# A change to a kernel

A Trainium2 kernel in raw Bass. Each change is traced through the code before it is run; then its result is given, and at the end why.

## The inputs

From the reference program:

~~~python
D_MODEL = 2048
BATCH = 1
SEQ = 256
DEPTH = 2
CHUNK = 64
N_MIXERS = 2
N_RET_LAYERS = (DEPTH + 1) // 2
N_SSD_LAYERS = DEPTH // 2
RMS_EPS = 1e-6
RET_HEAD_DK = 256
RET_HEADS = D_MODEL // RET_HEAD_DK
RET_QK = RET_HEADS * RET_HEAD_DK
RET_HEAD_DV = 2 * RET_HEAD_DK
RET_V = RET_HEADS * RET_HEAD_DV
RET_IN = 2 * RET_QK + 2 * RET_V
ROPE_BASE = 10000.0
GN_EPS = 1e-5
SSD_EXPAND = 2
SSD_D_INNER = SSD_EXPAND * D_MODEL
SSD_HEADDIM = 64
SSD_HEADS = SSD_D_INNER // SSD_HEADDIM
SSD_GROUPS = 8
SSD_HEADS_PER_GROUP = SSD_HEADS // SSD_GROUPS
SSD_STATE = 128
SSD_CONV_W = 4
SSD_CONV_DIM = SSD_D_INNER + 2 * SSD_GROUPS * SSD_STATE
SSD_IN = SSD_D_INNER + SSD_CONV_DIM + SSD_HEADS
SSD_NORM_GROUPS = SSD_GROUPS
D_FF = 4 * D_MODEL
kernel_name = "hybrid_retention_ssd_sandwich_trunk"
_drawn_inputs = setup_inputs
def setup_inputs(seed: int = 0) -> dict:
    key = jax.random.key(seed)
    ks = jax.random.split(key, 20)
    f32 = jnp.float32
    def nrm(k, shape, scale):
        return jax.random.normal(k, shape, f32) * scale
    def gain(k, shape):
        return 1.0 + 0.05 * jax.random.normal(k, shape, f32)
    x = jax.random.normal(ks[0], (BATCH, SEQ, D_MODEL), f32)
    norm_mix_pre = gain(ks[1], (DEPTH, D_MODEL))
    norm_mix_post = gain(ks[2], (DEPTH, D_MODEL))
    norm_ffn_pre = gain(ks[3], (DEPTH, D_MODEL))
    norm_ffn_post = gain(ks[4], (DEPTH, D_MODEL))
    ret_w_in = nrm(ks[5], (N_RET_LAYERS, D_MODEL, RET_IN), D_MODEL ** -0.5)
    ret_gn_w = gain(ks[6], (N_RET_LAYERS, RET_V))
    ret_w_out = nrm(ks[7], (N_RET_LAYERS, RET_V, D_MODEL), RET_V ** -0.5)
    ssd_w_in = nrm(ks[8], (N_SSD_LAYERS, D_MODEL, SSD_IN), D_MODEL ** -0.5)
    ssd_conv_w = nrm(ks[9], (N_SSD_LAYERS, SSD_CONV_W, SSD_CONV_DIM), SSD_CONV_W ** -0.5)
    ssd_conv_b = nrm(ks[10], (N_SSD_LAYERS, SSD_CONV_DIM), 0.02)
    dt0 = jnp.exp(jax.random.uniform(ks[11], (N_SSD_LAYERS, SSD_HEADS), f32,
                                     math.log(1e-3), math.log(1e-1)))
    ssd_dt_bias = dt0 + jnp.log(-jnp.expm1(-dt0))
    ssd_a_log = jnp.log(jax.random.uniform(ks[12], (N_SSD_LAYERS, SSD_HEADS), f32, 1.0, 16.0))
    ssd_d = gain(ks[13], (N_SSD_LAYERS, SSD_HEADS))
    ssd_norm_w = gain(ks[14], (N_SSD_LAYERS, SSD_D_INNER))
    ssd_w_out = nrm(ks[15], (N_SSD_LAYERS, SSD_D_INNER, D_MODEL), SSD_D_INNER ** -0.5)
    mlp_w_up = nrm(ks[16], (DEPTH, D_MODEL, D_FF), D_MODEL ** -0.5)
    mlp_w_down = nrm(ks[17], (DEPTH, D_FF, D_MODEL), D_FF ** -0.5)
    return {"x": x,
            "norm_mix_pre": norm_mix_pre, "norm_mix_post": norm_mix_post,
            "norm_ffn_pre": norm_ffn_pre, "norm_ffn_post": norm_ffn_post,
            "ret_w_in": ret_w_in, "ret_gn_w": ret_gn_w, "ret_w_out": ret_w_out,
            "ssd_w_in": ssd_w_in, "ssd_conv_w": ssd_conv_w, "ssd_conv_b": ssd_conv_b,
            "ssd_dt_bias": ssd_dt_bias, "ssd_a_log": ssd_a_log, "ssd_d": ssd_d,
            "ssd_norm_w": ssd_norm_w, "ssd_w_out": ssd_w_out,
            "mlp_w_up": mlp_w_up, "mlp_w_down": mlp_w_down}
def setup_inputs(seed=0):
    import zlib
    import numpy as np
    out = dict(_drawn_inputs(seed))
    spreads = {}
    factors = {'ssd_conv_b': 4.194, 'ssd_d': 3.108}
    for name, (base, spread) in spreads.items():
        noise = np.random.default_rng([zlib.crc32(name.encode()), seed]).standard_normal(out[name].shape)
        drawn = base * np.exp(spread * noise) if base else spread * noise
        out[name] = __import__('jax').numpy.asarray(drawn.astype(out[name].dtype))
    for name, factor in factors.items():
        out[name] = (out[name] * factor).astype(out[name].dtype)
    return out
~~~

## The kernel

This version passes the check below. Parts that the changes do not touch are left out, as marked.

~~~python
from contextlib import ExitStack
import numpy as np
import concourse.bass as bass
from concourse import mybir
ALU = mybir.AluOpType
ACT = mybir.ActivationFunctionType
AX_X = mybir.AxisListType.X
F32 = mybir.dt.float32
F32R = mybir.dt.float32r
BF16 = mybir.dt.bfloat16
P = 128
SEQ = 256
T = SEQ // P
D = 2048
KT = D // P
NB = 512
CH = 8
CK = KT // CH
RAW = 4
SPLIT = 4
LEAD = 3
NBANK = 4
DECAY_CHUNK = 64
HEADS = 8
DK = 256
DV = 512
# ... lines 27 to 29 left out
SHEADS = 64
# ... lines 31 to 37 left out
U_RET, U_RET_OUT, U_MLP0, U_SSD, U_SSD_OUT, U_MLP1, U_END = 0, 24, 32, 64, 84, 92, 124
# ... lines 39 to 50 left out
F_PHASE = (F_PHASE0, F_PHASE1, F_PHASE2, F_PHASE3)
# ... lines 52 to 56 left out
NCOLS = COL_CONV + (TAPS + 1) * CONV_KT
CONST_LOADS = 6
class Fill:
    def __init__(self, static, turns=0):
        self.bank = static % NBANK
        self.full = turns * NBANK + (static + 1)
        self.turn = turns + static // NBANK
        self.static, self.turns = static, turns
    def __add__(self, n):
        return Fill(self.static + n, self.turns)
def squares_before(k):
    return 8 * k + (2 * GROUPS if k > 4 else 0)
def residual_source(k, b, t, drained, mw_ready):
    if k % 4 == 1:
        return drained[b % 2], 4 * ((B_RET_OUT if k == 1 else B_SSD_OUT) + b // 2) + 2 * (t + 1)
# ... lines 72 to 89 left out
def hybrid_trunk(nc, x, norm_mix_pre, norm_mix_post, norm_ffn_pre, norm_ffn_post, ret_w_in, ret_gn_w,
                 ret_w_out, ssd_w_in, ssd_conv_w, ssd_conv_b, ssd_dt_bias, ssd_a_log, ssd_d, ssd_norm_w,
                 ssd_w_out, mlp_w_up, mlp_w_down, rot_cos, rot_sin, ret_decay, masks, out):
    with ExitStack() as ctx:
        def sb(name, shape, dt=F32):
            return ctx.enter_context(nc.sbuf_tensor(name, shape, dt))
        def sem(name):
            return ctx.enter_context(nc.semaphore(name))
        h = sb("h", [P, T, D])
        ut_hi = sb("ut_hi", [P, KT, SEQ], F32R)
        ut_lo = sb("ut_lo", [P, KT, SEQ], F32R)
        yt_hi = sb("yt_hi", [P, 2 * KT, SEQ], F32R)
        yt_lo = sb("yt_lo", [P, 2 * KT, SEQ], F32R)
        w_raw = sb("w_raw", [P, RAW, CK, NB])
        w_hi = sb("w_hi", [P, SPLIT, CK, NB], F32R)
        w_lo = sb("w_lo", [P, SPLIT, CK, NB], F32R)
        cols = sb("cols", [P, NCOLS])
        mask = sb("mask", [P, 3, P])
        ident, upto, after = mask[:, 0, :], mask[:, 1, :], mask[:, 2, :]
# ... lines 109 to 111 left out
        rstd = sb("rstd", [P, 8, T])
        inv_ms = sb("inv_ms", [P, 2, T])
        rms_row = sb("rms_row", [P, SEQ])
        bn = sb("bn", [P, 4, 6])
        mv = sb("mv", [P, 4, 2])
        waited = sb("waited", [P, 1])
        head_var = sb("head_var", [P, 4])
        head_std = sb("head_std", [P, 4])
        head_rstd = sb("head_rstd", [P, 4])
        group_ssq = sb("group_ssq", [P, T])
        group_var = sb("group_var", [P, T])
# ... lines 123 to 131 stand in the diff
            v = arena[:, at:at + n]
            if len(shape) == 2:
                v = v.rearrange("p (a b) -> p a b", a=shape[0])
            if len(shape) == 3:
                v = v.rearrange("p (a b c) -> p a b c", a=shape[0], b=shape[1])
            return v
        cos_t = part(0, SEQ)
        sin_t = part(SEQ, SEQ)
        rms_cols0 = part(512, T, P)
        rot_a = part(1024, 2, NB)
# ... lines 142 to 148 stand in the diff
        rows = part(10752, 4, P)
        acc = part(0, T, D)
        mw = part(4096, T, D)
        zt = part(8192, 2, 2, NB)
        wpost = part(10240, D)
# ... lines 154 to 163 left out
        masked_hi = yt_hi[:, 24:32, :].rearrange("p (i k) n -> p i (k n)", i=4)
        masked_lo = yt_lo[:, 24:32, :].rearrange("p (i k) n -> p i (k n)", i=4)
# ... lines 166 to 169 left out
        da = part(12800, T, SHEADS)
# ... lines 171 to 179 left out
        gemm = ctx.enter_context(nc.psum_tensor("gemm", [P, 2, T, NB], F32))
        banks = ctx.enter_context(nc.psum_tensor("banks", [P, NBANK, NB], F32))
        raw_full = [sem(f"raw_full{i}") for i in range(RAW)]
        hi_ready, lo_ready, chunk_done = sem("hi_ready"), sem("lo_ready"), sem("chunk_done")
        drained = [sem(f"drained{i}") for i in range(2)]
        bank_full = sem("bank_full")
        consumed = [sem(f"consumed{i}") for i in range(NBANK)]
        x_full = [sem(f"x_full{i}") for i in range(4)]
        pre_full, mask_full, const_full, cols_full, cols_ready = sem("pre_full"), sem("mask_full"), sem("const_full"), sem("cols_full"), sem("cols_ready")
        rot_full, ssdc_full = sem("rot_full"), sem("ssdc_full")
        decay_full, wpost_full, dtw_full = sem("decay_full"), sem("wpost_full"), sem("dtw_full")
        ut_hi_ready, yt_hi_ready, ht_hi_ready = sem("ut_hi_ready"), sem("yt_hi_ready"), sem("ht_hi_ready")
# ... lines 192 to 197 stand in the diff
        conv_done = sem("conv_done")
        squared, acc_zero, mw_ready = sem("squared"), sem("acc_zero"), sem("mw_ready")
        dtw_hi_ready, dtw_lo_ready = sem("dtw_hi_ready"), sem("dtw_lo_ready")
        dt_abs, dt_exp, a_exp, da_ready = sem("dt_abs"), sem("dt_exp"), sem("a_exp"), sem("da_ready")
        woff_ready, conv_silu, bcg_ready = sem("woff_ready"), sem("conv_silu"), sem("bcg_ready")
        da_hi_ready, da_lo_ready = sem("da_hi_ready"), sem("da_lo_ready")
        da_masked, m_done, x_ready, gated = sem("da_masked"), sem("m_done"), sem("x_ready"), sem("gated")
        group_var_ready = sem("group_var_ready")
        group_std_ready, group_rstd_ready = sem("group_std_ready"), sem("group_rstd_ready")
        group_scaled, out_done = sem("group_scaled"), sem("out_done")
        def residual_half(engine, k, j, t):
            ready, n = residual_source(k, j // 2, t, drained, mw_ready)
            engine.wait_ge(ready, n)
# ... lines 211 to 217 left out
            else:
                engine.scalar_tensor_tensor(out=h[:, t, c], in0=mw[:, t, c], scalar=rstd[:, k, t:t + 1], in1=h[:, t, c],
                                            op0=ALU.mult, op1=ALU.add).then_inc(h_dve_ready, 1)
# ... lines 221 to 234 left out
        def _(sp):
            def load_unit(u, w, kt0, col, before={}):
                for c in range(CH):
                    if c in before:
                        before[c]()
                    free = u * CH + (c - RAW + 1)
                    if not isinstance(free, int) or free > 0:
                        sp.wait_ge(lo_ready, free)
# ... lines 243 to 263 left out
            def load_ssd_rows():
                for dst, src in ((d_bc, ssd_d), (a_bc, ssd_a_log), (dtb_bc, ssd_dt_bias)):
                    sp.dma_start(dst, src.to_broadcast([P, SHEADS])).then_inc(ssdc_full, 16)
# ... lines 267 to 312 left out
        def _(pe):
            def chunk(u, c, hi, lo, kt0, par, start, stop):
                pe.wait_ge(lo_ready, u * CH + (c + 1))
                s = c % SPLIT
                for kk in range(CK):
# ... lines 318 to 320 left out
                    for t in range(T):
                        o = gemm[:, par, t, :]
                        a_hi, a_lo = hi[:, k, P * t:P * (t + 1)], lo[:, k, P * t:P * (t + 1)]
# ... lines 324 to 339 left out
            def unit(u, par, turn, hi=ut_hi, lo=ut_lo, kt0=0, start=True, stop=True, turned=False, before={}, after_={}):
                if start and (not isinstance(turn, int) or turn > 0):
                    pe.wait_ge(drained[par], turn * 4)
                for c in range(CH):
                    for f in before.get(c, ()):
                        f()
                    if turned:
                        chunk_t(u, c, par)
                    else:
                        chunk(u, c, hi, lo, kt0, par, start, stop)
                    for f in after_.get(c, ()):
                        f()
            def unit_t(u, par, turn, before={}, after_={}):
                unit(u, par, turn, turned=True, before=before, after_=after_)
            def free(f):
                if not isinstance(f.turn, int) or f.turn > 0:
                    pe.wait_ge(consumed[f.bank], f.turn)
            def turn_to_channels(f, src):
                free(f)
                for kk in range(2):
                    for t in range(T):
                        at = SEQ * kk + P * t
                        tr = pe.transpose(banks[:, f.bank, at:at + P], src(t, kk), ident)
                tr.then_inc(bank_full, 1)
            def norm_fill(phase, j):
                if phase == 0:
                    pe.wait_ge(x_full[j // 2], 16)
                else:
                    wait_h(pe, 2 * phase - 1, j)
                turn_to_channels(Fill(F_PHASE[phase] + j),
                                 lambda t, kk: h[:, t, P * (2 * j + kk):P * (2 * j + kk + 1)])
# ... lines 371 to 376 stand in the diff
                for i, n in enumerate(parts):
                    tr = pe.transpose(gemm[:, 1, 0, at:at + n], rows[0:n, i, :], ident[0:n, 0:n])
# ... lines 379 to 384 stand in the diff
                    columns(pre_full, 16, (COL_FFN,))
                aft = {c: [lambda c=c: norm_fill(phase, c + 3)] for c in range(5)}
                aft[0].insert(0, lambda: norm_fill(phase, 2))
                if phase == 0:
                    aft[5] = [lambda: pe.wait_ge(cols_ready, 1), lambda: columns(const_full, 16 * CONST_LOADS, (128, 96, 96, 48))]
                for c, fs in more.items():
                    aft[c] = aft.get(c, []) + list(fs)
                unit_t(u, 0, turn, before={c: [lambda c=c: ut_ready(phase, c)] for c in range(CH)}, after_=aft)
            def rms_fill(f, n, src):
# ... lines 394 to 397 left out
                tr.then_inc(bank_full, 1)
            def scores(p, f, hh):
                pe.wait_ge(rot_done, p * 8 + (4 + 2 * (hh + 1)))
                for mt in range(T):
                    g = f + (2 * hh + mt)
                    free(g)
                    w = SEQ - P * mt
                    for k in range(2):
# ... lines 406 to 423 stand in the diff
                for j in range(2):
                    turn_to_channels(f + (2 * hh + j),
                                     lambda t, kk: sg[:, hh, t, P * (2 * j + kk):P * (2 * j + kk + 1)])
            def pair_fill(p, idx):
                return Fill(F_RET + idx, p * 3)
            def pair_rest(p):
                u, b = p * 6 + U_RET, p * 3 + B_RET
                unit_t(u + 1, 1, b, after_={1: [lambda: rms_fill(Fill(F_ROW0), 1, rms_cols0)]} if isinstance(p, int) else {})
# ... lines 432 to 440 stand in the diff
            first_unit(0, U_RET, B_RET)
            pe.wait_ge(cols_ready, 2)
            pair_rest(0)
            with pe.Fori(1, PAIRS) as p:
                unit_t(p * 6 + U_RET, 0, p * 3 + B_RET, after_=pair_tail(p - 1))
                pair_rest(p)
            def yt_wait(f):
                return [lambda: pe.wait_ge(consumed[f.bank], f.turn + 1)]
            def out_projection(u0, b0, tail0, tail1, waits0, waits1):
                for b in range(4):
                    unit(u0 + 2 * b, b % 2, b0 + b // 2, yt_hi, yt_lo, 0, True, False,
                         after_=tail0 if b == 0 else {}, before=waits0 if b == 0 else {})
                    unit(u0 + 2 * b + 1, b % 2, b0 + b // 2, yt_hi, yt_lo, KT, False, True,
                         after_=tail1 if b == 0 else {}, before=waits1 if b == 0 else {})
            out_projection(
                U_RET_OUT, B_RET_OUT, pair_tail(3), {},
                {0: [w for j in range(4) for w in yt_wait(pair_fill(2, 8 + j))]},
                {4 + j: yt_wait(pair_fill(3, 8 + j)) for j in range(4)})
# ... lines 459 to 475 left out
            def dt_product():
# ... lines 477 to 487 left out
                m_.then_inc(bank_full, 1)
            def dt_back():
                f = Fill(F_DT)
                pe.wait_ge(consumed[f.bank], f.turn + 1)
# ... lines 492 to 496 left out
                tr.then_inc(bank_full, 1)
            def decay_sums():
# ... lines 499 to 502 left out
                pe.matmul(banks[:, f.bank, SHEADS:2 * SHEADS], upto, da[:, 1, :], start=True, stop=True
                          ).then_inc(bank_full, 1)
            def group_cb(g, f):
                pe.wait_ge(bcg_ready, g + 1)
                free(f)
                pe.matmul(banks[:, f.bank, 0:SEQ], bcg[:, 0, 0:P], bcg[:, 1, :], start=True, stop=True)
                pe.matmul(banks[:, f.bank, SEQ:SEQ + P], bcg[:, 0, P:SEQ], bcg[:, 1, P:SEQ], start=True, stop=True
                          ).then_inc(bank_full, 1)
# ... lines 511 to 518 stand in the diff
                for t in range(T):
                    free(f + t)
                    for k in range(4):
                        b_ = pe.transpose(banks[:, (f + t).bank, P * k:P * (k + 1)],
                                          conv[:, k, P * t:P * (t + 1)], ident)
                    b_.then_inc(bank_full, 1)
            def group_y(g, f):
                pe.wait_ge(x_ready, g * 5 + 3)
                pe.wait_ge(m_done, g * 4 + 4)
                for t in range(T):
# ... lines 529 to 533 left out
                    y_.then_inc(bank_full, 1)
                free(f + 2)
                pe.matmul(banks[:, (f + 2).bank, :], cb[:, 1, :], xoff, start=True, stop=True
                          ).then_inc(bank_full, 1)
# ... lines 538 to 571 left out
        def _(act):
            def slot(u, c):
# ... lines 574 to 580 left out
                act.activation(w_hi[:, c % SPLIT, :, :], w_raw[:, c % RAW, :, :], ACT.Copy
                               ).then_inc(hi_ready, 1)
            def unit(u, at={}):
                for c in range(CH):
                    slot(u, c)
                    for f in at.get(c, ()):
                        f()
            def block_done(u):
# ... lines 589 to 602 stand in the diff
                act.activation(junk[:, t, :], src, ACT.Square, accum_out=total).then_inc(squares_done, 1)
            def norm_hi(phase, j):
                split_fill(Fill(F_PHASE[phase] + j), ut_hi, 2 * j, COL_PRE[phase] + 2 * j, ut_hi_ready)
            def squares(phase, b):
                if phase == 0:
# ... lines 608 to 616 left out
            def first_unit(phase, u, more={}):
# ... lines 618 to 621 left out
                at = {c: [lambda c=c: norm_hi(phase, c + 2)] for c in range(6)}
# ... lines 623 to 638 left out
            def pair_fill(p, idx):
                return Fill(F_RET + idx, p * 3)
            def evacuate_block(u, par, dst, func, k):
                block_done(u)
                act.wait_ge(rstd_ready, k + 1)
# ... lines 644 to 649 stand in the diff
            def heads_hi(p, hh):
                for j in (2 * hh, 2 * hh + 1):
                    split_fill(pair_fill(p, 8 + j), yt_hi, p * 8 + 2 * j, p * 8 + (COL_GN + 2 * j), yt_hi_ready)
            def pair_rest(p):
# ... lines 654 to 661 stand in the diff
                        2: [lambda: head_root(p)], 6: [lambda: heads_hi(p, 0)]}
            first_unit(0, U_RET)
            pair_rest(0)
            with act.Fori(1, PAIRS) as p:
                unit(p * 6 + U_RET, pair_tail(p - 1))
# ... lines 667 to 672 left out
            def out_projection(u0, k, post, tail0, tail1):
                for b in range(4):
                    at = dict(tail0) if b == 0 else {0: [lambda b=b: square_block(u0 + 2 * b - 1, (b - 1) % 2, k, b - 1)]}
                    unit(u0 + 2 * b, at)
                    at = dict(tail1) if b == 0 else {}
# ... lines 678 to 682 left out
            def mlp(phase, u0, post):
                def hidden(g, j):
                    block_done(g * 8 + (u0 + j))
                    for i in range(2):
                        act.activation(zt[:, j % 2, i, :], gemm[:, j % 2, i, :], ACT.Relu).then_inc(drained[j % 2], 2)
                def hidden_hi(g, j):
                    for i in range(2):
                        act.wait_ge(squared, (g + (phase // 2) * FF_GROUPS) * 8 + (2 * j + i + 1))
                        act.activation(yt_hi[:, 4 * j + 2 * i:4 * j + 2 * i + 2, :].rearrange("p a b -> p (a b)"),
                                       zt[:, j % 2, i, :], ACT.Copy).then_inc(ht_hi_ready, 1)
# ... lines 693 to 698 left out
                def square_acc(d):
                    for t in range(T):
                        act.wait_ge(drained[d % 2], (b_last + d // 2) * 4 + 2 * (t + 1))
# ... lines 702 to 712 left out
                rest(FF_GROUPS - 1, True)
                square_acc(3)
            mlp(1, U_MLP0, norm_ffn_post[0:1, :])
            def dt_hi():
                act.wait_ge(dtw_full, 16)
# ... lines 718 to 726 stand in the diff
            def exp_a():
                act.wait_ge(ssdc_full, 48)
                act.activation(a_bc, a_bc, ACT.Exp).then_inc(a_exp, 1)
            def exp_edges():
                f = Fill(F_DECAY)
                act.wait_ge(bank_full, f.full)
                act.activation(edge, banks[:, f.bank, 0:2 * SHEADS].rearrange("p (a b) -> p a b", a=2), ACT.Exp
                               ).then_inc(consumed[f.bank], 1)
            def dt_out():
                f = Fill(F_DT)
                act.wait_ge(bank_full, f.full)
                act.activation(dt_t[0:SHEADS, :], banks[0:SHEADS, f.bank, 0:SEQ], ACT.Copy).then_inc(consumed[f.bank], 1)
            def conv_out(n, i, dst):
                act.wait_ge(conv_done, n + (i + 1))
                act.activation(dst, conv[:, 2 * i:2 * i + 2, :], ACT.Silu).then_inc(conv_silu, 1)
            def exp_seg(f, i):
                g = f + i
                act.wait_ge(bank_full, g.full)
                act.activation(mm[:, i, :], banks[:, g.bank, :], ACT.Exp).then_inc(consumed[g.bank], 1)
# ... lines 746 to 755 left out
            def bc_silu(k, c0=3):
                dst = (bt, ct)[k // 2]
# ... lines 758 to 795 left out
        def _(dve):
            steps = Steps()
            def slot(u, c):
# ... lines 799 to 802 left out
                dve.tensor_tensor(w_lo[:, c % SPLIT, :, :], w_raw[:, c % RAW, :, :],
                                  w_hi[:, c % SPLIT, :, :].bitcast(F32), ALU.subtract).then_inc(lo_ready, 1)
            def unit(u, at={}):
                for c in range(CH):
                    slot(u, c)
                    for f in at.get(c, ()):
                        f()
# ... lines 810 to 822 stand in the diff
                        op0=ALU.mult, op1=ALU.subtract)
                s_.then_inc(consumed[f.bank], 1)
            def norm_lo(phase, j):
                split_fill(Fill(F_PHASE[phase] + j), ut_hi, ut_lo, 2 * j, COL_PRE[phase] + 2 * j,
                           ut_hi_ready, 8 * phase + j + 1)
# ... lines 828 to 833 left out
            def inverse(k):
                dve.wait_ge(std_ready, k + 1)
                dve.reciprocal(rstd[:, k, :], std[:, k, :]).then_inc(rstd_ready, 1)
            def pre_norm(phase):
# ... lines 838 to 840 left out
                if phase % 2 == 1:
                    dve.wait_ge(rstd_ready, 2 * phase + 1)
                    n = steps.next()
                    r = rstd[:, 2 * phase, :]
                    dve.tensor_tensor(inv_ms[:, phase // 2, :], r, r, ALU.mult).then_inc(dve_step, 1)
                    dve.wait_ge(dve_step, n)
            def residual(k, j):
                if j == 0:
                    dve.wait_ge(rstd_ready, k + 1)
# ... lines 850 to 855 left out
            def first_unit(phase, u, more={}, late=()):
                at = {c: [lambda c=c: norm_lo(phase, c + 2)] for c in range(6)}
# ... lines 858 to 874 left out
            def copy_columns(n, a, b):
                dve.wait_ge(cols_full, n + 1)
                dve.tensor_copy(cols[:, a:b], gemm[:, 1, 0, a:b]).then_inc(cols_ready, 1)
# ... lines 878 to 884 left out
            def pair_fill(p, idx):
                return Fill(F_RET + idx, p * 3)
            def spread_rms(k, dst):
                dve.wait_ge(rstd_ready, k + 1)
                dve.tensor_copy(dst, rstd[:, k, :].unsqueeze(2).to_broadcast([P, T, P])).then_inc(rms_cols_ready, 1)
            def scale_tables():
                dve.wait_ge(rot_full, 32)
                f = Fill(F_ROW0)
                dve.wait_ge(bank_full, f.full)
                n = steps.next()
                dve.tensor_tensor(cos_t, cos_t, banks[:, f.bank, 0:SEQ], ALU.mult).then_inc(dve_step, 1)
                dve.tensor_tensor(sin_t, sin_t, banks[:, f.bank, 0:SEQ], ALU.mult).then_inc(consumed[f.bank], 1)
                dve.wait_ge(dve_step, n)
                dve.wait_ge(consumed[f.bank], f.turn + 1)
            def rotate(p, k):
# ... lines 900 to 902 left out
                for hh in range(2):
                    for dst, table in ((rot_a, cos_t), (rot_b, sin_t)):
                        r_ = dve.tensor_tensor(dst[:, hh, :].rearrange("p (i n) -> p i n", i=2),
                                               gemm[:, k, hh, :].rearrange("p (i n) -> p i n", i=2),
                                               table.unsqueeze(1).to_broadcast([P, 2, SEQ]), ALU.mult)
                    r_.then_inc(drained[k], 2)
            def decay_scores(p, hh):
                dve.wait_ge(decay_full, p * 16 + 16)
                for mt in range(T):
                    f = pair_fill(p, 2 * hh + mt)
                    dve.wait_ge(bank_full, f.full)
# ... lines 914 to 919 stand in the diff
                    i = 2 * hh + t
                    dve.wait_ge(bank_full, f.full)
                    n = steps.next()
                    dve.bn_stats(bn[:, i, :], banks[:, f.bank, :]).then_inc(dve_step, 1)
                    dve.wait_ge(dve_step, n)
# ... lines 925 to 928 left out
            def head_gate(p, hh):
                dve.wait_ge(drained[hh], (p * 3 + (B_RET + 2)) * 4 + 4)
                for t in range(T):
                    f = pair_fill(p, 4 + 2 * hh + t)
                    i = 2 * hh + t
                    dve.scalar_tensor_tensor(out=sg[:, hh, t, :], in0=banks[:, f.bank, :], scalar=mv[:, i, 0:1],
                                             in1=sg[:, hh, t, :], op0=ALU.subtract, op1=ALU.mult
                                             ).then_inc(consumed[f.bank], 1)
# ... lines 937 to 941 left out
            def heads_lo(p, hh):
                for j in (2 * hh, 2 * hh + 1):
                    split_fill(pair_fill(p, 8 + j), yt_hi, yt_lo, p * 8 + 2 * j, p * 8 + (COL_GN + 2 * j),
                               yt_hi_ready, p * 4 + (j + 1))
            def pair_rest(p):
                u = p * 6 + U_RET
                if isinstance(p, int):
                    unit(u + 1, {0: [lambda: spread_rms(0, rms_cols0)], 2: [scale_tables, lambda: rotate(p, 0)]})
# ... lines 950 to 957 stand in the diff
                        6: [lambda: heads_lo(p, 0)]}
            first_unit(0, U_RET)
            pair_rest(0)
            with dve.Fori(1, PAIRS) as p:
                steps.loop(p - 1, 8)
                unit(p * 6 + U_RET, pair_tail(p - 1))
# ... lines 964 to 966 left out
            def weigh_tile(par, b, n, t):
                dve.wait_ge(squares_done, squares_before(1 if n == 1 else 5) + 2 * b + t + 1)
                dve.tensor_tensor(mw[:, t, NB * b:NB * (b + 1)], gemm[:, par, t, :],
                                  wpost[:, NB * b:NB * (b + 1)], ALU.mult).then_inc(drained[par], 2)
# ... lines 971 to 975 left out
            def out_projection(u0, b0, n, tail0, tail1):
                for b in range(4):
                    at = dict(tail0) if b == 0 else {0: [lambda b=b: weigh_block(u0 + 2 * b - 1, (b - 1) % 2, b - 1, n)]}
# ... lines 979 to 983 left out
            def mlp(phase, u0, b0):
                def hidden_lo(g, j):
                    for i in range(2):
                        dve.wait_ge(ht_hi_ready, (g + (phase // 2) * FF_GROUPS) * 8 + (2 * j + i + 1))
                        k = 4 * j + 2 * i
                        dve.tensor_tensor(yt_lo[:, k:k + 2, :].rearrange("p a b -> p (a b)"), zt[:, j % 2, i, :],
                                          yt_hi[:, k:k + 2, :].rearrange("p a b -> p (a b)").bitcast(F32),
                                          ALU.subtract).then_inc(ht_lo_ready, 1)
                def add_block(u, d):
                    block_done(u)
                    dve.wait_ge(acc_zero, phase // 2 + 1)
                    for t in range(T):
                        a = acc[:, t, NB * d:NB * (d + 1)]
                        dve.scalar_tensor_tensor(out=a, in0=gemm[:, d % 2, t, :], scalar=inv_ms[:, phase // 2, t:t + 1],
                                                 in1=a, op0=ALU.mult, op1=ALU.add).then_inc(drained[d % 2], 2)
# ... lines 999 to 1020 left out
            def dt_input():
                f = Fill(F_DT_BACK)
                dve.wait_ge(bank_full, f.full)
                dve.wait_ge(rstd_ready, 5)
                dve.wait_ge(ssdc_full, 48)
                for t in range(T):
                    s_ = dve.scalar_tensor_tensor(out=dx[:, t, :], in0=banks[:, f.bank, SHEADS * t:SHEADS * (t + 1)],
                                                  scalar=rstd[:, 4, t:t + 1], in1=dtb_bc, op0=ALU.mult, op1=ALU.add)
                s_.then_inc(consumed[f.bank], 1)
                dve.wait_ge(consumed[f.bank], f.turn + 1)
                dve.scalar_tensor_tensor(out=de, in0=dx, scalar=-1.0, in1=dx, op0=ALU.mult, op1=ALU.max
                                         ).then_inc(dt_abs, 1)
            def dt_chain():
# ... lines 1034 to 1043 left out
                chained(lambda: dve.scalar_tensor_tensor(out=dp, in0=dp, scalar=1.0, in1=ds_,
                                                         op0=ALU.add, op1=ALU.mult))
                chained(lambda: dve.tensor_scalar(dx, dx, 0.0, None, ALU.max))
                chained(lambda: dve.scalar_tensor_tensor(out=dt, in0=dp, scalar=2.0, in1=dx,
                                                         op0=ALU.mult, op1=ALU.add))
                for t in range(T):
                    s_ = dve.scalar_tensor_tensor(out=da[:, t, :], in0=dt[:, t, :], scalar=-1.0, in1=a_bc,
                                                  op0=ALU.mult, op1=ALU.mult)
# ... lines 1052 to 1058 stand in the diff
                dve.wait_ge(consumed[f.bank], f.turn + 1)
                dve.tensor_tensor(woff, edge[:, 0, :], dt[:, 0, :], ALU.mult).then_inc(woff_ready, 1)
            def conv_columns(k):
                chained(lambda: dve.tensor_copy(
                    gcol, cols[:, COL_CONV:NCOLS].rearrange("p (a k) -> p a k", k=CONV_KT)[:, :, bass.ds(k, 4)]))
            def load_rms_row():
                f = Fill(F_ROW2)
                dve.wait_ge(bank_full, f.full)
                dve.tensor_copy(rms_row[:, :], banks[:, f.bank, 0:SEQ]).then_inc(consumed[f.bank], 1)
                dve.wait_ge(consumed[f.bank], f.turn + 1)
            def before_conv(u, par, turn):
                block_done(u)
                for i in range(2):
                    dve.tensor_tensor(pre[:, i, :].rearrange("p (a n) -> p a n", a=2),
                                      gemm[:, par, i, :].rearrange("p (a n) -> p a n", a=2),
                                      rms_row[:, :].unsqueeze(1).to_broadcast([P, 2, SEQ]), ALU.mult
                                      ).then_inc(drained[par], 2)
                dve.wait_ge(drained[par], turn * 4 + 4)
            def convolve(i, n):
                if not isinstance(n, int) or n > 0:
                    dve.wait_ge(conv_silu, n)
                for kk in range(2):
                    k = 2 * i + kk
                    s = steps.next()
                    dve.tensor_scalar(conv[:, k, :], pre[:, i, SEQ * kk:SEQ * (kk + 1)], gcol[:, 3, k:k + 1],
                                      gcol[:, 4, k:k + 1], ALU.mult, ALU.add).then_inc(dve_step, 1)
                for back in (1, 2, 3):
                    for kk in range(2):
                        k = 2 * i + kk
                        dve.wait_ge(dve_step, s - 1 + kk)
# ... lines 1089 to 1097 left out
            def mask_cb(f):
                dve.wait_ge(bank_full, f.full)
# ... lines 1100 to 1102 left out
                c_.then_inc(consumed[f.bank], 1)
            def weigh_scores(f, fcb, i):
                g = f + i
                dve.wait_ge(consumed[g.bank], g.turn + 1)
                if i == 0:
                    dve.wait_ge(consumed[fcb.bank], fcb.turn + 1)
# ... lines 1109 to 1111 left out
            def x_back(f):
                for t in range(T):
                    g = f + t
                    dve.wait_ge(bank_full, g.full)
                    dve.tensor_copy(yy[:, t, :], banks[:, g.bank, :]).then_inc(consumed[g.bank], 1)
            def gather_y(g, f):
                dve.wait_ge(x_ready, g * 5 + 5)
                for t in range(T):
                    fb = f + t
                    dve.wait_ge(bank_full, fb.full)
                    dve.tensor_tensor(yy[:, t, :], banks[:, fb.bank, :], yy[:, t, :], ALU.add
                                      ).then_inc(consumed[fb.bank], 1)
                fb = f + 2
                dve.wait_ge(bank_full, fb.full)
# ... lines 1126 to 1188 left out
        def _(pool):
            steps = pool_steps
            def rotate_add(p, k):
                dst = (qt, kt_)[k]
                for hh in range(2):
                    pool.wait_ge(drained[k], (p * 3 + B_RET) * 4 + 2 * (hh + 1))
# ... lines 1195 to 1198 left out
            def heads_scale(p):
                pool.wait_ge(head_rstd_ready, p + 1)
                for i in range(4):
                    if i % 2 == 0:
                        f = Fill(F_RET + 4 + i, p * 3)
                        pool.wait_ge(consumed[f.bank], f.turn + 1)
                        f = f + 1
                        pool.wait_ge(consumed[f.bank], f.turn + 1)
                    y = sg[:, i // 2, i % 2, :]
                    pool.tensor_tensor(y, y, head_rstd[:, i:i + 1].to_broadcast([P, NB]), ALU.mult).then_inc(y_scaled, 1)
# ... lines 1209 to 1214 stand in the diff
                for j in range(pool_from(k), 8):
                    residual_half(pool, k, j, 1)
            def mlp(phase, u0, b0):
                residual(2 * phase - 1)
                pool.memset(acc, 0.0).then_inc(acc_zero, 1)
                with pool.Fori(0, FF_GROUPS) as g:
                    for j in range(4):
                        for i in range(2):
                            pool.wait_ge(drained[j % 2], (g * 4 + (b0 + j // 2)) * 4 + 2 * (i + 1))
                            z = zt[:, j % 2, i, :]
                            pool.tensor_tensor(z, z, z, ALU.mult).then_inc(squared, 1)
                pool.wait_ge(wpost_full, 16 * (phase + 1))
                for d in range(4):
                    for t in range(T):
                        pool.wait_ge(drained[d % 2], (b0 + 14 + d // 2) * 4 + 2 * (t + 1))
                        c = slice(NB * d, NB * (d + 1))
                        pool.tensor_tensor(mw[:, t, c], acc[:, t, c], wpost[:, c], ALU.mult).then_inc(mw_ready, 1)
# ... lines 1232 to 1246 left out
            def x_products(g, back):
# ... lines 1248 to 1251 left out
                for t in range(T):
                    f = back + t
                    pool.wait_ge(consumed[f.bank], f.turn + 1)
# ... lines 1255 to 1261 left out
            def gate(g, f):
                for i in range(3):
                    pool.wait_ge(consumed[(f + i).bank], (f + i).turn + 1)
                n = steps.next()
                pool.tensor_tensor(yy[:, 1, :], yy[:, 1, :], yoff, ALU.add).then_inc(pool_step, 1)
                pool.wait_ge(drained[1], (g + (B_SSD + 2)) * 4 + 4)
                pool.tensor_tensor(yy[:, 0, :], yy[:, 0, :], sz[:, 0, :], ALU.mult).then_inc(gated, 1)
                pool.wait_ge(pool_step, n)
                pool.tensor_tensor(yy[:, 1, :], yy[:, 1, :], sz[:, 1, :], ALU.mult).then_inc(gated, 1)
            def group_scale(g):
                pool.wait_ge(group_rstd_ready, g + 1)
                for t in range(T):
                    pool.tensor_tensor(yy[:, t, :], yy[:, t, :], group_rstd[:, t:t + 1].to_broadcast([P, NB]),
                                       ALU.mult).then_inc(group_scaled, 1)
# ... lines 1276 to 1301 left out
def _constants():
# ... lines 1303 to 1310 left out
    full = np.exp(np.abs(n[:, None] - n[None, :])[None] * log_gamma[:, None, None]) * seen * DK ** -0.5
# ... lines 1312 to 1338 left out
~~~

## The check

Each version is built for the chip and then run in the instruction-level simulator with its race detector on. The run must end, and the outputs must be finite and agree with the reference within bounds. A version can fail by a data race, a semaphore race, a deadlock, NaN or inf, wrong values, a read of memory that it has not written, or a refusal by the build. The simulator fills memory that was never written with NaN and refuses most reads of bytes that still belong to an earlier tile.

## Change 1, to the kernel above

~~~diff
--- before.py
+++ after.py
@@ -123,9 +123,10 @@
         group_std = sb("group_std", [P, T])
         group_rstd = sb("group_rstd", [P, T])
         junk = sb("junk", [P, T, NB], BF16)
-        after_r = sb("after_r", [P, P], F32R)
-        da_hi = sb("da_hi", [P, T, SHEADS], F32R)
-        da_lo = sb("da_lo", [P, T, SHEADS], F32R)
+        split = sb("split", [P, 2 * 384], F32R)
+        sd_hi, sd_lo = split[:, 0:384], split[:, 384:768]
+        after_r = split[:, 0:P]
+        da_hi, da_lo = (split[:, a:a + T * SHEADS].rearrange("p (t h) -> p t h", t=T) for a in (128, 256))
         arena = sb("arena", [P, 13568])
         def part(at, *shape):
             n = int(np.prod(shape))
@@ -142,7 +143,7 @@
         rot_b = part(2048, 2, NB)
         qt = part(3072, 2, 2, SEQ)
         kt_ = part(4096, 2, 2, SEQ)
-        vv = part(5120, 2, T, DV)
+        v_hi, v_lo = (y[:, 24:32, :].rearrange("p (h t k) n -> p h t (k n)", h=2, t=T) for y in (yt_hi, yt_lo))
         sg = part(7168, 2, T, DV)
         sd = part(9216, 2, 384)
         decay = part(9984, 2, 384)
@@ -192,6 +193,7 @@
         h_dve_ready, h_pool_ready, squares_done = sem("h_dve_ready"), sem("h_pool_ready"), sem("squares_done")
         var_ready, std_ready, rstd_ready = sem("var_ready"), sem("std_ready"), sem("rstd_ready")
         dve_step, pool_step = sem("dve_step"), sem("pool_step")
+        v_hi_ready, sd_hi_ready, sd_lo_ready = sem("v_hi_ready"), sem("sd_hi_ready"), sem("sd_lo_ready")
         rot_done, head_var_ready, head_std_ready = sem("rot_done"), sem("head_var_ready"), sem("head_std_ready")
         head_rstd_ready, y_scaled = sem("head_rstd_ready"), sem("y_scaled")
         rms_cols_ready, ht_lo_ready = sem("rms_cols_ready"), sem("ht_lo_ready")
@@ -371,6 +373,11 @@
             def ut_ready(phase, j):
                 f = Fill(F_PHASE[phase] + j)
                 pe.wait_ge(consumed[f.bank], f.turn + 1)
+            def keep_warm(phase):
+                f = Fill(F_PHASE[phase])
+                free(f)
+                for i in range(14):
+                    pe.matmul(banks[:, f.bank, :], ut_hi[:, 0, 0:P], w_hi[:, 3, 1, :], start=True, stop=True)
             def columns(loaded, n_loaded, parts):
                 pe.wait_ge(loaded, n_loaded)
                 at = 0
@@ -379,6 +386,8 @@
                     at += n
                 tr.then_inc(cols_full, 1)
             def first_unit(phase, u, turn, more={}):
+                if phase > 0:
+                    keep_warm(phase)
                 for j in range(2):
                     norm_fill(phase, j)
                 if phase == 0:
@@ -406,18 +415,19 @@
                         s_ = pe.matmul(banks[:, g.bank, 0:w], kt_[:, hh, k, P * mt:P * (mt + 1)],
                                        qt[:, hh, k, P * mt:SEQ], start=(k == 0), stop=(k == 1))
                     s_.then_inc(bank_full, 1)
-            def values(p, fs, f, hh):
-                for mt in range(T):
-                    g = fs + (2 * hh + mt)
-                    pe.wait_ge(consumed[g.bank], g.turn + 1)
+            def values(p, f, hh):
+                pe.wait_ge(sd_lo_ready, p * 2 + (hh + 1))
                 pe.wait_ge(drained[hh], (p * 3 + (B_RET + 1)) * 4 + 4)
                 for t in range(T):
                     g = f + (2 * hh + t)
                     free(g)
                     o = banks[:, g.bank, :]
-                    v_ = pe.matmul(o, sd[:, hh, P * t:P * (t + 1)], vv[:, hh, 0, :], start=True, stop=(t == 0))
-                    if t == 1:
-                        v_ = pe.matmul(o, sd[:, hh, 256:384], vv[:, hh, 1, :], start=False, stop=True)
+                    for mt in range(t + 1):
+                        at = P * t if mt == 0 else 256
+                        a_hi, a_lo = sd_hi[:, at:at + P], sd_lo[:, at:at + P]
+                        pe.matmul(o, a_hi, v_hi[:, hh, mt, :], start=(mt == 0), stop=False)
+                        pe.matmul(o, a_hi, v_lo[:, hh, mt, :], start=False, stop=False)
+                        v_ = pe.matmul(o, a_lo, v_hi[:, hh, mt, :], start=False, stop=(mt == t))
                     v_.then_inc(bank_full, 1)
             def heads_out(f, p, hh):
                 pe.wait_ge(y_scaled, p * 4 + 2 * (hh + 1))
@@ -432,9 +442,8 @@
                 unit(u + 2, 0, b + 1)
                 unit(u + 3, 1, b + 1, after_={3: [lambda: scores(p, pair_fill(p, 0), 0)],
                                               5: [lambda: scores(p, pair_fill(p, 0), 1)]})
-                unit(u + 4, 0, b + 2)
-                unit(u + 5, 1, b + 2, after_={1: [lambda: values(p, pair_fill(p, 0), pair_fill(p, 4), 0)],
-                                              3: [lambda: values(p, pair_fill(p, 0), pair_fill(p, 4), 1)]})
+                unit(u + 4, 0, b + 2, after_={1: [lambda: values(p, pair_fill(p, 4), 0)]})
+                unit(u + 5, 1, b + 2, after_={1: [lambda: values(p, pair_fill(p, 4), 1)]})
             def pair_tail(p):
                 return {5: [lambda: heads_out(pair_fill(p, 8), p, 0)], 7: [lambda: heads_out(pair_fill(p, 8), p, 1)]}
             pe.wait_ge(mask_full, 16)
@@ -511,8 +520,8 @@
             def group_seg(g, f, i):
                 pe.wait_ge(da_masked, g * 4 + (i + 1))
                 free(f + i)
-                pe.matmul(banks[:, (f + i).bank, :], after_r[:, :], masked_hi[:, i, :], start=True, stop=False)
-                pe.matmul(banks[:, (f + i).bank, :], after_r[:, :], masked_lo[:, i, :], start=False, stop=True
+                pe.matmul(banks[:, (f + i).bank, :], after_r, masked_hi[:, i, :], start=True, stop=False)
+                pe.matmul(banks[:, (f + i).bank, :], after_r, masked_lo[:, i, :], start=False, stop=True
                           ).then_inc(bank_full, 1)
             def back_fills(g, f):
                 pe.wait_ge(conv_silu, g * 2 + 10)
@@ -589,14 +598,9 @@
                 act.wait_ge(chunk_done, u * CH + CH)
             def split_fill(f, dst, k, col, ready):
                 act.wait_ge(bank_full, f.full)
-                if col is None:
-                    act.activation(dst[:, bass.ds(k, 2), :].rearrange("p a b -> p (a b)"), banks[:, f.bank, :], ACT.Copy
-                                   ).then_inc(ready, 1)
-                    return
                 for kk in range(2):
-                    s_ = act.activation(dst[:, k + kk, :], banks[:, f.bank, SEQ * kk:SEQ * (kk + 1)], ACT.Copy,
-                                        scale=cols[:, bass.ds(col + kk, 1)])
-                s_.then_inc(ready, 1)
+                    act.activation(dst[:, k + kk, :], banks[:, f.bank, SEQ * kk:SEQ * (kk + 1)], ACT.Copy,
+                                   scale=cols[:, bass.ds(col + kk, 1)]).then_inc(ready, 1)
             def square(src, t, total, n):
                 if not isinstance(n, int) or n >= T:
                     act.wait_ge(squares_done, n - (T - 1))
@@ -644,6 +648,19 @@
                 for t in range(T):
                     act.activation(dst[:, t, :], gemm[:, par, t, :], func, scale=rstd[:, k, t:t + 1]
                                    ).then_inc(drained[par], 2)
+            def values_hi(p, hh):
+                block_done(p * 6 + (U_RET + 2 + hh))
+                act.wait_ge(rstd_ready, 1)
+                for t in range(T):
+                    act.activation(v_hi[:, hh, t, :], gemm[:, hh, t, :], ACT.Copy, scale=rstd[:, 0, t:t + 1]
+                                   ).then_inc(v_hi_ready, 1)
+            def scores_hi(p, hh):
+                for mt in range(T):
+                    f = pair_fill(p, 2 * hh + mt)
+                    act.wait_ge(consumed[f.bank], f.turn + 1)
+                if hh == 1 or not isinstance(p, int):
+                    act.wait_ge(bank_full, pair_fill(p, 5 if hh == 1 else -5).full)
+                act.activation(sd_hi, sd[:, hh, :], ACT.Copy).then_inc(sd_hi_ready, 1)
             def head_root(p):
                 act.wait_ge(head_var_ready, p + 1)
                 act.activation(head_std[:, :], head_var[:, :], ACT.Sqrt).then_inc(head_std_ready, 1)
@@ -654,8 +671,8 @@
                 u = p * 6 + U_RET
                 unit(u + 1)
                 unit(u + 2)
-                unit(u + 3, {0: [lambda: evacuate_block(u + 2, 0, vv[:, 0], ACT.Copy, 0)]})
-                unit(u + 4, {0: [lambda: evacuate_block(u + 3, 1, vv[:, 1], ACT.Copy, 0)]})
+                unit(u + 3, {0: [lambda: values_hi(p, 0)], 5: [lambda: scores_hi(p, 0)]})
+                unit(u + 4, {0: [lambda: values_hi(p, 1)], 3: [lambda: scores_hi(p, 1)]})
                 unit(u + 5, {0: [lambda: evacuate_block(u + 4, 0, sg[:, 0], ACT.Silu, 0)]})
             def pair_tail(p):
                 return {0: [lambda: evacuate_block(p * 6 + (U_RET + 5), 1, sg[:, 1], ACT.Silu, 0)],
@@ -718,9 +735,9 @@
                 act.activation(yt_hi[:, 28:32, :].rearrange("p a b -> p (a b)"),
                                dt_raw.rearrange("p a b -> p (a b)"), ACT.Copy).then_inc(dtw_hi_ready, 1)
             def split_da():
-                act.activation(after_r[:, :], after, ACT.Copy)
+                act.activation(after_r, after, ACT.Copy)
                 act.wait_ge(da_ready, 1)
-                act.activation(da_hi[:, :, :], da, ACT.Copy).then_inc(da_hi_ready, 1)
+                act.activation(da_hi, da, ACT.Copy).then_inc(da_hi_ready, 1)
             def exp_abs():
                 act.wait_ge(dt_abs, 1)
                 act.activation(de, de, ACT.Exp, scale=-1.0).then_inc(dt_exp, 1)
@@ -810,13 +827,8 @@
             def block_done(u):
                 dve.wait_ge(chunk_done, u * CH + CH)
             def split_fill(f, hi, lo, k, col, ready, n):
-                dve.wait_ge(ready, n)
-                if col is None:
-                    dve.tensor_tensor(lo[:, k:k + 2, :].rearrange("p a b -> p (a b)"), banks[:, f.bank, :],
-                                      hi[:, k:k + 2, :].rearrange("p a b -> p (a b)").bitcast(F32),
-                                      ALU.subtract).then_inc(consumed[f.bank], 1)
-                    return
                 for kk in range(2):
+                    dve.wait_ge(ready, n * 2 + (kk - 1))
                     s_ = dve.scalar_tensor_tensor(
                         out=lo[:, k + kk, :], in0=banks[:, f.bank, SEQ * kk:SEQ * (kk + 1)],
                         scalar=cols[:, bass.ds(col + kk, 1)], in1=hi[:, k + kk, :].bitcast(F32),
@@ -914,6 +926,12 @@
                     a, w = 256 * mt, SEQ - P * mt
                     dve.tensor_tensor(sd[:, hh, a:a + w], banks[:, f.bank, 0:w], decay[:, hh, a:a + w], ALU.mult
                                       ).then_inc(consumed[f.bank], 1)
+            def values_lo(p, hh):
+                for t in range(T):
+                    dve.wait_ge(v_hi_ready, p * 4 + (2 * hh + t + 1))
+                    dve.scalar_tensor_tensor(out=v_lo[:, hh, t, :], in0=gemm[:, hh, t, :], scalar=rstd[:, 0, t:t + 1],
+                                             in1=v_hi[:, hh, t, :].bitcast(F32), op0=ALU.mult, op1=ALU.subtract
+                                             ).then_inc(drained[hh], 2)
             def head_stats(p, hh):
                 for t in range(T):
                     f = pair_fill(p, 4 + 2 * hh + t)
@@ -950,8 +968,9 @@
                 else:
                     unit(u + 1, {0: [lambda: rotate(p, 0)]})
                 unit(u + 2, {0: [lambda: rotate(p, 1)]})
-                unit(u + 3, {4: [lambda: decay_scores(p, 0)], 6: [lambda: decay_scores(p, 1)]})
-                unit(u + 4)
+                unit(u + 3, {0: [lambda: values_lo(p, 0)], 4: [lambda: decay_scores(p, 0)],
+                             6: [lambda: decay_scores(p, 1)]})
+                unit(u + 4, {0: [lambda: values_lo(p, 1)]})
                 unit(u + 5, {2: [lambda: head_stats(p, 0), lambda: head_gate(p, 0)], 4: [lambda: head_stats(p, 1)]})
             def pair_tail(p):
                 return {0: [lambda: head_variance(p)], 1: [lambda: head_gate(p, 1)], 3: [lambda: head_inverse(p)],
@@ -1052,7 +1071,7 @@
                 s_.then_inc(da_ready, 1)
             def split_da():
                 dve.wait_ge(da_hi_ready, 1)
-                dve.tensor_tensor(da_lo[:, :, :], da, da_hi[:, :, :].bitcast(F32), ALU.subtract
+                dve.tensor_tensor(da_lo, da, da_hi.bitcast(F32), ALU.subtract
                                   ).then_inc(da_lo_ready, 1)
             def edge_weights():
                 f = Fill(F_DECAY)
@@ -1209,6 +1228,10 @@
             with pool.Fori(0, PAIRS) as p:
                 rotate_add(p, 0)
                 rotate_add(p, 1)
+                for hh in range(2):
+                    pool.wait_ge(sd_hi_ready, p * 2 + (hh + 1))
+                    pool.tensor_tensor(sd_lo, sd[:, hh, :], sd_hi.bitcast(F32), ALU.subtract
+                                       ).then_inc(sd_lo_ready, 1)
                 heads_scale(p)
             def residual(k):
                 pool.wait_ge(rstd_ready, k + 1)
~~~

### Trace

1. Hunks in order.
   - `after_r`, `da_hi` and `da_lo` become views of a new SBUF tensor `split`, whose 0:384 is `sd_hi` and 384:768 is `sd_lo`.
   - `vv` in the arena goes. `v_hi`/`v_lo` become views of `yt_hi`/`yt_lo[:, 24:32, :]`.
   - New semaphores: `v_hi_ready`, `sd_hi_ready`, `sd_lo_ready`.
   - PE: `keep_warm` (14 matmuls into the bank of `Fill(F_PHASE[phase])`); `values` becomes three-term products with new waits and earlier placement.
   - ACT: `split_fill` loses the `col is None` branch and increments `ready` once per half; `values_hi` and `scores_hi` are new.
   - DVE: `split_fill` waits per half; `values_lo` is new.
   - Pool: two subtractions per pair, writing `sd_lo`.

2. Views. `split` is 768 words. `after_r` is 0:128, `da_hi` 128:256 and `da_lo` 256:384, all inside `sd_hi`. `v_hi`: 8 tiles × 256 = 2048 = 2·2·512, so "p (h t k) n" with k=2 gives 512 columns. Retention values come long before SSD's `split_da`. PE's last read of `sd_hi` precedes later `chunk_done` increments that ACT's later slots depend on, so the reuse is ordered by PE's program order. The shapes hold.

3. Does `yt[24:32]` collide with the retention output? Pair p writes tiles `p * 8 + 2 * j`, so only pair 3 reaches 24..31. Its `heads_hi` waits for `bank_full` of fills 8..11, issued on PE after `values(3, 1)`. The Trainium skill's TensorE page says matmuls start and complete in program order, so the reads of `v_hi`/`v_lo` are over. Closed.

4. `keep_warm`. It reads `ut_hi[:, 0, 0:P]` and `w_hi[:, 3, 1, :]` with only `free(f)` in front. Can ACT overwrite `w_hi` slot 3 meanwhile? Slot 3 last held chunk 7 of the unit before, for which PE waited on `lo_ready`. ACT's next write there is `slot(u, 0)`, which follows `norm_hi(phase, 0)`. That waits for a `bank_full` that PE raises after `keep_warm`. `ut_hi[:, 0]` is written by `norm_hi(phase, 0)`, which waits for the first fill's `bank_full`, also later. The bank is rewritten by the transposes of the same fill, behind the same engine. Harmless on the printed lines.

5. Values, pair 0. ACT `values_hi(0, 0)` after `slot(u+3, 0)` waits for chunk_done of u+2, and writes `v_hi` t=0,1 (`v_hi_ready` 1, 2). DVE `values_lo(0, 0)` waits for 1 then 2, reads `gemm[:, 0, t]`, and raises `drained[0]` by 4. Each t has its own bank (512 fp32), and DVE reads t=0 only after ACT has finished t=0. `values` waits for `drained[hh]` at `(B_RET + 1) * 4 + 4`, the same total as before. For p=1 ACT overwrites `v_hi` behind `block_done`, which follows the earlier `values` on PE. Pair 3: waits 13..16 match sixteen increments. Consistent.

6. Scores. `scores_hi(p, 0)` waits for `consumed` of fills 0,1 (DVE `decay_scores`), covering all 384 columns of `sd`. Before overwriting `sd_hi` it waits for fill 5 (hh=1) or fill −5, that is pair p−1's fill 7, hh=0. These are the last reads by `values(p, 0)` and `values(p-1, 1)`. Pool reads `sd_hi` before raising `sd_lo_ready`, on which those `values` waited, so its read is covered too. Pool overwrites `sd_lo` only after the next `sd_hi_ready`, behind the same fill. DVE's next rewrite of `sd` waits for score fills issued on PE after `values`. No gap here.

7. Deadlock? ACT at u+4 c=3 needs fill 5, issued by PE after chunk 1 of u+4. That chunk needs slots 5,6 of u+3. DVE stops after slot 0 in `values_lo(p, 1)` for ACT's `values_hi(p, 1)`, which runs at c=0. `values(p, 0)` needs `sd_lo_ready` from Pool, which follows ACT's c=5 of u+3. Every wait points backwards. Fill order on PE stays 0..11. Pool touches SBUF only. No cycle.

8. The products. t=0: at=0, three matmuls, start on the first, stop on the third. t=1: at=128 with mt=0, then 256 with mt=1, start only at mt=0. These match the old slices. Values are right.

9. `split_fill` counts. ACT gives 2 increments per fill. For phase 0, j=0, n=1: DVE waits for 1 (kk=0), then 2 (kk=1). Last ut fill, n=32: 63, 64. For yt, p=1, j=0: n=5, 9 and 10. Numbers agree. Whether an omitted caller passes `col=None` cannot be seen.

10. What runs at the same time in step 9? ACT, kk=0, reads `banks[:, f.bank, 0:256]` and increments; it goes straight on to kk=1, reading `banks[:, f.bank, 256:512]`. DVE, released by `dve.wait_ge(ready, n * 2 + (kk - 1))` at 1, reads `banks[:, f.bank, 0:256]`. Both halves are in one 2 KiB bank (NB=512 fp32), on all four quadrants. Before the change DVE waited for the single increment on ACT's last half. Does anything now order ACT's second read against DVE's first? `consumed` comes only after DVE's kk=1, and ACT waits on nothing between its halves. Nothing does.

11. Is read against read harmless? The PSUM page of the Trainium skill says no: two engines in one bank and quadrant at once raise a collision, ScalarE read with VectorE read included, even at disjoint columns, and readers get wrong data. The kernel elsewhere orders such pairs: `weigh_tile` waits for `squares_done` before reading a `gemm` bank that ACT's square only reads. `values_lo` also keeps ACT and DVE on different banks.

12. How soon? At phase 0, j=0, the first split. DVE often sits at this wait, so the overlap is likely on that very fill, and it recurs in every norm phase and in `heads_hi`/`heads_lo`. The addresses are disjoint, so a detector going by bytes alone would miss it; one that knows banks reports it.

13. Weighing. Buffers, counts and waits of the three-term values hold, and no cycle was found. The one fault is the unordered ACT and DVE access to one PSUM bank in `split_fill`, met at the first fill. Residual doubt lies in whether two reads count for the check. Forecast: a PSUM bank conflict reported as a race.

Verdict before the run: it fails with a data race (chance of passing: 24 in 100).

### Result

The version failed with a data race.

~~~text
PsumBankConflict: PSUM bank conflict (core 0): DVE READ(banks) and the earlier Activation READ(banks) both use PSUM bank 4, partitions 0-31, and nothing orders them: the earlier instruction is Activation instruction #4 and engine DVE is only synchronized with Activation instructions through #3.
Prior Instruction I-13152 : ACT Activation out=[dt.float32r@ut_hi_set+256:[[4096, 128], [1, 256]]] in=[dt.float32@banks_set+256:[[2048, 128], [1, 256]], 0, dt.float32@cols_set+1:[[368, 128], [1, 1]], 0] func=ActivationFunctionType.Copy  update:S[ut_hi_ready]++1
Current Instruction I-16406 : DVE TensorScalarPtr wait:S[ut_hi_ready]>=1 out=[dt.float32r@ut_lo_set:[[4096, 128], [1, 256]]] in=[dt.float32@banks_set:[[2048, 128], [1, 256]], dt.float32@cols_set:[[368, 128], [1, 1]], dt.float32@ut_hi_set:[[4096, 128], [1, 256]]] op0=AluOpType.mult reverse0=False op1=AluOpType.subtract reverse1=False apply_transpose=False is_tensor_scalar_addr=False is_scalar_tensor_tensor=True is_tensor_tensor_scan=False negate_second_output=False 
~~~

## Trying a fix

Step 10 found it: Activation instruction #4 is the kk=1 read at `banks_set+256`; DVE's kk=0 read at `banks_set` waits only for `ut_hi_ready` 1, hence synchronization through #3. DVE must await both increments, `n * 2`, before its first read in `split_fill`.

~~~diff
--- before.py
+++ after.py
@@ -828,6 +828,6 @@
                 dve.wait_ge(chunk_done, u * CH + CH)
             def split_fill(f, hi, lo, k, col, ready, n):
+                dve.wait_ge(ready, n * 2)
                 for kk in range(2):
-                    dve.wait_ge(ready, n * 2 + (kk - 1))
                     s_ = dve.scalar_tensor_tensor(
                         out=lo[:, k + kk, :], in0=banks[:, f.bank, SEQ * kk:SEQ * (kk + 1)],
~~~

Waiting for `n * 2` orders both ACT reads before either DVE read, in the norm phases and in `heads_lo`. ACT waits on nothing between its halves, so no cycle is added, and the last phase still ends at count 64. The remaining risk is a fault hidden behind this first fill, in `keep_warm`, the `split` views or left-out lines; the waits of the values path traced cleanly. Chance of passing: 86 in 100.

The patched version passed the check.

The pass confirms the cause: with both increments awaited, the message is gone and no second fault shows. The patched version was not run on a chip. The patch cures the fault: neither DVE read enters the bank before both ACT reads have ended. It gives up the overlap of DVE's first half with ACT's second. ACT still counts per half, but no printed line now needs the odd counts. No other printed place needs mending.

## Why change 1 failed

The rule: two engines may not be in one PSUM bank and quadrant at once, reads included, whatever the columns. The Trainium skill's PSUM page states it. Before the change, ACT raised `ready` only on its second half, and DVE's `dve.wait_ge(ready, n)` stood in front of both its reads.

A run on a chip could go wrong wherever the two reads overlap in time (not run): the same page gives this pairing as measured to raise `PSUM_COLLISION`, and says that colliding readers mostly get wrong data, fewer elements of it for footprints below a whole bank.

The trace in hindsight. The verdict before the run was right, and steps 10 and 11 decided it. Step 12's "likely on that very fill" was a guess about timing, but the message does name the first fill. Step 9 left open whether an omitted caller passes `col=None`; such a call would fail at `col + kk` when the kernel is built, and the patched version, which also lacks that branch, built and passed. The result settles step 13's doubt: two reads count for the check. No second fault was named.

To carry over. When one semaphore increment after several accesses to a PSUM bank is split into one per part, check that the waiting engine cannot read or write that bank in the same quadrants while the first engine still reads or writes its remaining part, even at other columns.
